# A change to a kernel

A Trainium2 kernel in raw Bass. Each change is traced through the code before it is run; then its result is given, and at the end why.

## The inputs

From the reference program:

~~~python
D_MODEL = 2048
BATCH = 1
SEQ = 256
DEPTH = 2
MIX_WIDTH = D_MODEL
EPS = 1e-6
LRU_WIDTH = MIX_WIDTH // 2
LRU_BLOCKS = 8
LRU_BLOCK_W = LRU_WIDTH // LRU_BLOCKS
CONV_W = 4
LRU_C = 8.0
MLSTM_WIDTH = MIX_WIDTH // 2
MLSTM_HEADS = 4
MLSTM_DV = MLSTM_WIDTH // MLSTM_HEADS
MLSTM_DK = MLSTM_DV // 2
MLSTM_QK = MLSTM_HEADS * MLSTM_DK
MLSTM_CHUNK = 128
AB_IN = 2 * LRU_WIDTH + 2 * MLSTM_QK + 2 * MLSTM_WIDTH + 2 * MLSTM_HEADS
SB_HEADS = 16
SB_HEAD_DIM = MIX_WIDTH // SB_HEADS
SB_BLOCK = 128
FFN_HIDDEN = ((8 * D_MODEL // 3 + 255) // 256) * 256
kernel_name = "hybrid_rglru_mlstm_stickbreaking_adaln"
_drawn_inputs = setup_inputs
def setup_inputs(seed: int = 0) -> dict:
    key = jax.random.key(seed)
    ks = jax.random.split(key, 24)
    f32 = jnp.float32
    ne, no = (DEPTH + 1) // 2, DEPTH // 2
    def nrm(k, shape, scale):
        return jax.random.normal(k, shape, f32) * scale
    u = jax.random.uniform(ks[13], (ne, LRU_WIDTH), f32, 0.9, 0.999)
    mlstm_gate_b = jnp.stack([nrm(ks[14], (ne, MLSTM_HEADS), 0.1),
                              jax.random.uniform(ks[15], (ne, MLSTM_HEADS), f32, 3.0, 6.0)], axis=1)
    return {
        "x": nrm(ks[0], (BATCH, SEQ, D_MODEL), 1.0),
        "c": nrm(ks[1], (BATCH, D_MODEL), 1.0),
        "ada_w": nrm(ks[2], (DEPTH, 2, D_MODEL, 3 * D_MODEL), 0.5 * D_MODEL ** -0.5),
        "ada_b": nrm(ks[3], (DEPTH, 2, 3 * D_MODEL), 0.02),
        "norm_g": 1.0 + nrm(ks[4], (DEPTH, 2, D_MODEL), 0.02),
        "final_g": 1.0 + nrm(ks[5], (D_MODEL,), 0.02),
        "ffn_w1": nrm(ks[6], (DEPTH, D_MODEL, FFN_HIDDEN), D_MODEL ** -0.5),
        "ffn_w3": nrm(ks[7], (DEPTH, D_MODEL, FFN_HIDDEN), D_MODEL ** -0.5),
        "ffn_w2": nrm(ks[8], (DEPTH, FFN_HIDDEN, D_MODEL), FFN_HIDDEN ** -0.5),
        "ab_w_in": nrm(ks[9], (ne, D_MODEL, AB_IN), D_MODEL ** -0.5),
        "ab_w_out": nrm(ks[10], (ne, MIX_WIDTH, D_MODEL), MIX_WIDTH ** -0.5),
        "lru_conv_w": nrm(ks[11], (ne, CONV_W, LRU_WIDTH), CONV_W ** -0.5),
        "lru_conv_b": nrm(ks[12], (ne, LRU_WIDTH), 0.02),
        "lru_gate_w": nrm(ks[16], (ne, 2, LRU_BLOCKS, LRU_BLOCK_W, LRU_BLOCK_W), LRU_BLOCK_W ** -0.5),
        "lru_gate_b": nrm(ks[17], (ne, 2, LRU_WIDTH), 0.02),
        "lru_lambda": jnp.log(u) - jnp.log1p(-u),
        "mlstm_gate_b": mlstm_gate_b,
        "mlstm_norm_g": 1.0 + nrm(ks[18], (ne, MLSTM_WIDTH), 0.02),
        "sb_w_qkv": nrm(ks[19], (no, D_MODEL, 3 * SB_HEADS * SB_HEAD_DIM), D_MODEL ** -0.5),
        "sb_w_out": nrm(ks[20], (no, SB_HEADS * SB_HEAD_DIM, D_MODEL), (SB_HEADS * SB_HEAD_DIM) ** -0.5),
    }
def setup_inputs(seed=0):
    import zlib
    import numpy as np
    out = dict(_drawn_inputs(seed))
    spreads = {}
    factors = {'norm_g': 4.498,
     'final_g': 7.544,
     'lru_conv_b': 8.0,
     'lru_gate_b': 8.0,
     'mlstm_norm_g': 27.36}
    for name, (base, spread) in spreads.items():
        noise = np.random.default_rng([zlib.crc32(name.encode()), seed]).standard_normal(out[name].shape)
        drawn = base * np.exp(spread * noise) if base else spread * noise
        out[name] = __import__('jax').numpy.asarray(drawn.astype(out[name].dtype))
    for name, factor in factors.items():
        out[name] = (out[name] * factor).astype(out[name].dtype)
    return out
~~~

## The kernel

This version passes the check below. Parts that the changes do not touch are left out, as marked.

~~~python
from contextlib import ExitStack
import concourse.bass as bass
from concourse import mybir
ALU = mybir.AluOpType
ACT = mybir.ActivationFunctionType
AX = mybir.AxisListType
F32 = mybir.dt.float32
F32R = mybir.dt.float32r
P = 128
T = 256
D = 2048
KT = D // P
FFN = 5632
FT = FFN // P
EPS = 1e-6
HM = 4
# ... lines 17 to 19 left out
LT = 8
LRU_C = 8.0
GROUPS = [16, 16, 12]
CH = 4
HALF = D // 2
HK = KT // 2
NEVER = -1e30
CREDIT = 4
EARLY = 2 * KT
# ... lines 29 to 32 left out
FFN_BODIES = sum(UP) + DOWN * len(GROUPS)
IN0 = 0
OUT0 = IN0 + 6
FFN0 = OUT0 + DOWN
IN1 = FFN0 + FFN_BODIES
OUT1 = IN1 + 12
FFN1 = OUT1 + DOWN
BODIES = FFN1 + FFN_BODIES
# ... lines 41 to 47 stand in the diff
            body(i + first, kind, q, i + i0, i * (units // 2) + pair, units)
    def ffn(first, layer):
# ... lines 50 to 67 left out
        else:
            for q in range(2):
                group(q, q * (UP[0] + DOWN) + 40, 2)
            bodies(b, UP[2], up, 64, 2, q=2)
            bodies(b + UP[2], 2, down + "short", 70, 2, q=2)
# ... lines 73 to 84 stand in the diff
    body(OUT0 + 3, "out0", 0, 3, 39, 2)
    between("norm", 1)
    ffn(FFN0, 0)
    between("norm", 2)
    body(IN1, "q", 0, 0, 72, 2, True)
# ... lines 90 to 99 stand in the diff
    bodies(OUT1 + 1, DOWN - 1, "out1", 85, 2, i0=1)
    between("norm", 3)
    ffn(FFN1, 1)
# ... lines 103 to 108 stand in the diff
    return units >= 0 or s < 2
def bass_trunk(nc, xT, c_row, wts, ada, ada_b, norm_g, wgate, conv, lru_w, lru_b, lam, gate_b, mnorm_g, out):
    with ExitStack() as ctx:
        def sb(name, shape, dt=F32):
            return ctx.enter_context(nc.sbuf_tensor(name, shape, dt))
        def sem(name):
# ... lines 115 to 125 stand in the diff
        cact = sb("cact", [P, D])
        work = sb("work", [P, 34, T])
# ... lines 128 to 141 left out
        convw = sb("convw", [P, LT, 5])
        lrub = sb("lrub", [P, 2, LT])
        lamb = sb("lamb", [P, LT])
        lamt = sb("lamt", [P, 4, LT])
        lruc = sb("lruc", [P, 2, LT])
        mng = sb("mng", [P, 8])
        gb = sb("gb", [HM, 2])
# ... lines 149 to 154 stand in the diff
            unit_done mod_added c_ready consts_ready pick_ready
            square_step variance_ready std_ready rstd_ready rstd_spread slope_ready scaled_ready
            hn_high_ready hn_ready final_ready
            silu_ready hidden_product hidden_high hidden_ready
# ... lines 159 to 173 stand in the diff
            return flat(work[:, bass.ds(i, 1), :])
        vtok = [flat(work[:, 16 + 4 * j:20 + 4 * j, :]) for j in range(2)]
        m_weight = flat(work[:, 24:27, :])[:, 0:T + P]
        m_score = flat(work[:, 24:27, :])[:, T + P:2 * (T + P)]
        m_floor = work[:, 27, :]
# ... lines 179 to 184 stand in the diff
        def s_tmp(w):
            return flat(work[:, 22 + 3 * w:25 + 3 * w, :]).rearrange("p (h n) -> p h n", h=2)
# ... lines 187 to 200 left out
        def unit_place(u):
            slot = (u + 2) % 4
# ... lines 203 to 213 stand in the diff
        @block.sync
        def _(sp):
# ... lines 216 to 228 stand in the diff
                        sp.wait_ge(S["unit_done"], pair * 2 + u + 1)
                        sp.dma_start(adaw[:, u % 2, :], ada[bass.ds(pair * 2 + u, 1), :, :].rearrange("a p n -> p (a n)"))\
                          .then_inc(ada_loaded[u % 2], 16)
            def between(name, c):
                if name == "prologue":
                    for k in range(KT):
                        for u in (2 * k, 2 * k + 1):
                            place, loaded, reused = unit_place(u)
                            if reused:
                                sp.wait_ge(S["unit_done"], u - 4 + 3)
                            sp.dma_start(place, ada[u, :, :]).then_inc(loaded, 16)
                        if k == 0:
                            for q in range(4):
                                sp.dma_start(x[:, 4 * q:4 * q + 4, :], xT[:, 4 * q:4 * q + 4, :]).then_inc(x_loaded[q], 16)
                        if k >= 3:
                            sp.wait_ge(S["start_done"], k - 2)
                        place, loaded = start_place(k)
                        sp.dma_start(place, wts[k, :, :]).then_inc(loaded, 16)
                    for s in range(CH):
                        if s < 2:
                            sp.wait_ge(S["start_done"], KT - 2 + s)
# ... lines 250 to 255 stand in the diff
                        sp.dma_start(out[:, 4 * j:4 * j + 4, :], x[:, 4 * j:4 * j + 4, :]).then_inc(S["stored"], 16)
                    sp.wait_ge(S["stored"], 64)
            run_stream(sp, body, between)
        @block.gpsimd
        def _(pool):
# ... lines 261 to 290 left out
            def between(name, c):
                if name == "norm":
                    squares(c)
                elif name == "scores":
                    for w in range(2):
                        pool.wait_ge(S["s_softplus"], c * 2 + w + 1)
                        for h in range(2):
                            for block in (slice(0, P), slice(T, T + P)):
                                m = s_soft(w)[:, h, block]
                                pool.affine_select(out=m, in_=m, compare_op=ALU.is_gt, fill=0.0, base=0,
                                                   pattern=[[1, P]], channel_multiplier=-1).then_inc(S["s_masked"], 1)
# ... lines 302 to 306 left out
            between("norm", 4)
        @block.scalar
        def _(act):
# ... lines 310 to 327 stand in the diff
                        dst = work_tile(i * tiles + (first + s))
                        act.activation(dst, ps[:, s, T:2 * T], ACT.Copy, scale=factor)\
                           .then_inc(S["half_stored"], 1)
# ... lines 331 to 338 stand in the diff
                act.wait_ge(S["variance_ready"], i + 1)
                act.activation(rstd[:, :], ps[:, 7, 0:2], ACT.Sqrt, scale=1.0 / D, bias=epsb[:, 0:1]).then_inc(S["std_ready"], 1)
# ... lines 341 to 345 left out
            def between(name, c):
# ... lines 347 to 355 left out
                elif name == "prologue":
# ... lines 357 to 364 left out
                    for k in range(KT):
                        if k == CONST_STEP:
                            act.wait_ge(S["lam_abs"], 1)
                            act.activation(lamt[:, 1, :], lamt[:, 0, :], ACT.Exp, scale=-1.0).then_inc(S["lam_exp"], 1)
                        act.wait_ge(S["start_scaled"], k + 1)
                        act.activation(hn_full[:, k, :], hn_full[:, k, :], ACT.Identity, bias=mod_vec(0)[:, k:k + 1])\
                           .then_inc(S["start_ready"], 1)
                    for b in range(4):
# ... lines 373 to 378 stand in the diff
                    act.activation(row(2), row(2), ACT.Ln, bias=ones[0:HM, 0:1]).then_inc(S["forget_log"], 1)
                elif name == "head":
# ... lines 381 to 391 left out
                    if c:
                        act.wait_ge(S["m_normed"], c)
                        act.activation(m_square, work[:, c - 1:c + 4:4, :], ACT.Square).then_inc(S["m_squared"], 1)
                elif name == "head_roots":
# ... lines 396 to 444 stand in the diff
                        act.activation(s_tmp(w), ps[:, 4 + 2 * w:6 + 2 * w, 0:T + P], ACT.Abs).then_inc(S["s_abs"], 1)
                        act.wait_ge(S["s_abs"], c * 2 + w + 1)
                        act.activation(s_tmp(w), s_tmp(w), ACT.Exp, scale=-1.0).then_inc(S["s_exp1"], 1)
                        act.wait_ge(S["s_exp1"], c * 2 + w + 1)
                        act.activation(s_tmp(w), s_tmp(w), ACT.Ln, bias=ones[:, 0:1]).then_inc(S["s_log"], 1)
# ... lines 450 to 460 left out
        def _(dve):
# ... lines 462 to 466 left out
            def split(n, s):
                for h in range(2):
                    dve.wait_ge(S["high_ready"], n * 8 + 2 * s + h + 1)
                    half = (2 * s + h) % 4
                    dve.tensor_tensor(wlow[:, half, :], raw[:, s, h * HALF:(h + 1) * HALF], whigh[:, half, :].bitcast(F32),
                                      ALU.subtract).then_inc(S["low_ready"], 1)
            def add_unit(place, u, first):
                if u == 0 and first is not None:
                    dve.wait_ge(S["mod_added"], first)
                dve.tensor_tensor_reduce(out=place, in0=place, in1=cact[:, :], scale=1.0, scalar=0.0, op0=ALU.mult,
                                         op1=ALU.add, accum_out=dots[:, u:u + 1]).then_inc(S["unit_done"], 1)
            def add_to_mod(first, units):
                dve.wait_ge(S["unit_done"], first + units + 2)
                columns = mod[:, bass.ds(first, units)]
# ... lines 481 to 487 stand in the diff
            def sum_halves(dst, s):
                dve.tensor_reduce(dst, halves_sum(s), AX.X, ALU.add).then_inc(S["chunks_evicted"], 1)
            def update_x(n, s, kind, q, i):
# ... lines 491 to 493 left out
                gate = mod[:, bass.ds(i * CH + (s + (3 * norm + 2) * KT), 1)]
                dve.wait_ge(S["mod_added"], units_count(3 * norm + 2))
                tmp = work[:, 8 + s, :]
                xm = x[:, m, :].rearrange("p a t -> p (a t)")
# ... lines 498 to 513 stand in the diff
                        dve.scalar_tensor_tensor(dst, ps[:, s, 0:T], factor, dst, ALU.mult, ALU.add).then_inc(S["chunks_evicted"], 1)
                    elif kind == "vs":
                        if s < 2:
                            dve.wait_ge(S["chunks_evicted"], n * CH + s + CREDIT)
                            dve.sem_inc(S["chunks_evicted"], 1)
                        elif s == 3:
                            for j in range(2):
                                dve.tensor_copy(s_vtok[:, j, :], ps[:, 2 + j, :]).then_inc(S["chunks_evicted"], 1)
                    elif kind[:2] == "up":
# ... lines 523 to 526 left out
                        else:
# ... lines 528 to 541 left out
                            dve.tensor_tensor(low, work[:, 6 + j, :], high.bitcast(F32), ALU.subtract).then_inc(S["hidden_ready"], 1)
                    else:
                        update_x(n, s, kind.replace("short", ""), q, i)
                        if update_first and units >= 0:
# ... lines 546 to 553 stand in the diff
                dve.wait_ge(S["small_loaded"], 16 * 6)
                dve.scalar_tensor_tensor(lamt[:, 0, :], lamb[:, :], -1.0, lamb[:, :], ALU.mult, ALU.max).then_inc(S["lam_abs"], 1)
                dve.tensor_scalar(lrub[:, :, :], lrub[:, :, :], 0.5, None, ALU.mult)
# ... lines 557 to 599 left out
            def between(name, c):
                if name == "start":
                    dve.sem_inc(S["unit_done"], 2)
                    dve.sem_inc(S["low_ready"], OUT0 * 8)
# ... lines 604 to 663 left out
                elif name == "head":
# ... lines 665 to 679 left out
                    if 0 < c < HM:
                        dve.wait_ge(S["m_squared"], c)
# ... lines 682 to 746 stand in the diff
                        dve.wait_ge(S["s_log"], c * 2 + w + 1)
                        dve.scalar_tensor_tensor(s_soft(w), z, 0.0, s_tmp(w), ALU.max, ALU.add).then_inc(S["s_softplus"], 1)
                elif name in ("values", "last_values"):
# ... lines 750 to 756 left out
        def _(pe):
            def fresh_half(n, kind):
                src = mid if kind[:3] == "out" else hn
                norm = {"up0": 0, "q": 1, "up1": 2}.get(kind)
                pe.wait_ge(S["chunks_evicted"], n * CH + 2)
# ... lines 762 to 767 stand in the diff
                            between("sums", 3)
                        elif kk == 12:
                            between("values", 3)
                        pe.wait_ge(S["s_low"], kk // 2 + 1 + 2)
# ... lines 772 to 774 left out
                    for s in range(2):
                        half = 2 * s + kk // HK
# ... lines 777 to 782 left out
            def tokens_body(n, kind, inner):
                for s in range(CH):
                    for h in range(2):
                        pe.wait_ge(S["low_ready"], n * 8 + 2 * s + h + 1)
                        half = (2 * s + h) % 4
                        for j in range(2):
                            tok = slice(j * P, j * P + P)
                            if s == 0 and h == 0:
                                pe.wait_ge(S["chunks_evicted"], n * CH + 3 + j)
                            for k in range(2):
                                kk = 4 * s + 2 * h + k
                                w = slice(k * 512, k * 512 + 512)
                                for first, a, b in ((kk == 0, 0, whigh), (False, 0, wlow), (False, 1, whigh)):
# ... lines 796 to 803 stand in the diff
                    pe.wait_ge(weight_loaded[s], weight_count(n, s))
# ... lines 805 to 812 stand in the diff
                pe.wait_ge(loaded, k // 3 * 16 + 16)
                for t in range(8):
                    ins = pe.matmul(ps[:, t // 2, t % 2 * T:t % 2 * T + T], place[:, t * P:t * P + P], hn_full[:, k, :],
# ... lines 816 to 826 left out
            def body(n, kind, q, i, pair, units, fresh=False, inner={}):
# ... lines 828 to 835 left out
                for s in range(2 if fresh else 0, CH):
                    pe.wait_ge(S["chunks_evicted"], n * CH + s + 1)
                    for h in range(2):
                        pe.wait_ge(S["low_ready"], n * 8 + 2 * s + h + 1)
                        half = (2 * s + h) % 4
                        for k in range(min(HK, kts - h * HK)):
# ... lines 842 to 850 left out
                            ins = pe.matmul(ps[:, s, :], whigh[:, half, w], src[:, kk, :, :], start=kk == 0, stop=kk == kts - 1,
                                            skip_group_check=True)
                            if k % 2 == 0:
# ... lines 854 to 861 stand in the diff
                if name == "start":
                    pe.sem_inc(S["halves_multiplied"], CREDIT)
                elif name == "prologue":
                    pe.wait_ge(S["consts_ready"], 5)
                    pe.wait_ge(S["squares_added"], 3)
                    for m in range(4):
                        ins = pe.matmul(ps[:, 7, 0:T], ones[:, :], start_squares[:, m, :], start=m == 0, stop=m == 3)
# ... lines 869 to 927 left out
                elif name == "head_roots":
# ... lines 929 to 933 left out
                    for v in range(2):
                        ins = pe.matmul(ps[0:HM, 4, 0:T], pick[:, 3, :], m_square[:, v, :], start=False, stop=v == 1,
                                        skip_group_check=True)
                    ins.then_inc(S["m_meansq"], 1)
                elif name == "mlstm_out":
                    pe.wait_ge(S["m_rstd_rows"], 1)
                    for h in range(HM):
                        ins = pe.matmul(ps[:, 4 + h // 2, h % 2 * T:h % 2 * T + T], head_row(h), row(6), start=True, stop=True)
# ... lines 942 to 956 stand in the diff
                    for w in range(2):
                        for h in (2 * w, 2 * w + 1):
                            q, k = work[:, h, :], work[:, 4 + h, :]
                            pe.matmul(ps[:, 4 + h, 0:T], k[:, 0:P], q, start=True, stop=False, skip_group_check=True)
                            ins = pe.matmul(ps[:, 4 + h, T:T + P], k[:, P:T], q[:, P:T], start=False, stop=False,
# ... lines 962 to 998 left out
    wts = np.zeros((KT + BODIES * CH, P, D), w_in.dtype)
# ... lines 1000 to 1004 left out
        first = 0
# ... lines 1006 to 1028 left out
    ada = ada_w.reshape(4, D, 3 * D).transpose(0, 2, 1).reshape(12, KT, P, D)
# ... lines 1030 to 1052 left out
~~~

## The check

Each version is built for the chip and then run in the instruction-level simulator with its race detector on. The run must end, and the outputs must be finite and agree with the reference within bounds. A version can fail by a data race, a semaphore race, a deadlock, NaN or inf, wrong values, a read of memory that it has not written, or a refusal by the build. The simulator fills memory that was never written with NaN and refuses most reads of bytes that still belong to an earlier tile.

## Change 1, to the kernel above

~~~diff
--- before.py
+++ after.py
@@ -41,7 +41,10 @@
 LAST_UPDATE = [None, OUT0, FFN0 + FFN_BODIES - DOWN, OUT1, BODIES - DOWN]
 UPDATES = {"out0": 0, "down0": KT, "out1": KT * 4, "down1": KT * 5}
 STORED = {"q": (0, 0, 0, 8, float(DH) ** -0.5), "k": (4, 0, 4, 8, 1.0)}
-FULL = {"o": 8, "x_branch": 16, "y_branch": 24}
+FULL = ("o", "x_branch", "y_branch")
+FULL_UNITS = (1, 2, 1, 2, 2, 2, 1, 2, 1, 2, 1, 2, 1, 1, 1, 1, 1, 1, 2, 1, 2, 2, 1, 1)
+FULL_RING = 6
+FULL_LOADS = 7
 def run_stream(eng, body, between):
     def bodies(first, count, kind, pair=0, units=0, q=0, i0=0):
         with eng.Fori(0, count) as i:
@@ -73,12 +76,15 @@
             bodies(b + UP[2] + 2, DOWN - 2, down + "short", q=2, i0=2)
     between("start", None)
     between("prologue", None)
-    body(IN0, "o", 0, 0, 16, 6, inner={0: ("gate_sums", None), 1: ("gate_rows", None), 3: ("head", 0)})
-    body(IN0 + 1, "o", 0, 1, 19, 6, inner={1: ("head", 1), 3: ("head", 2)})
-    body(IN0 + 2, "x_branch", 0, 0, 22, 6, inner={0: ("head", 3), 2: ("head", 4), 3: ("head_roots", None)})
-    body(IN0 + 3, "x_branch", 0, 1, 25, 6, inner={1: ("mlstm_out", None), 3: ("conv", None)})
-    body(IN0 + 4, "y_branch", 0, 0, 28, 6, inner={1: ("lru", 0), 3: ("lru_out", 0)})
-    body(IN0 + 5, "y_branch", 0, 1, 31, 4, inner={0: ("lru", 1), 3: ("lru_out", 1)})
+    body(IN0, "o", 0, 0, 16, 6, inner={0: [("gate_sums", None)], 1: [("gate_rows", None)], 3: [("head", 0)]})
+    body(IN0 + 1, "o", 0, 1, 19, 7, inner={1: [("head", 1)], 3: [("head", 2)]})
+    body(IN0 + 2, "x_branch", 0, 0, 22, 6, inner={0: [("conv", 0)], 1: [("head", 3), ("conv", 1)], 2: [("conv", 2)],
+                                                  3: [("head", 4), ("conv", 3)]})
+    body(IN0 + 3, "x_branch", 0, 1, 25, 4, inner={0: [("lru", 0), ("conv", 4)], 1: [("head_roots", None), ("conv", 5)],
+                                                  2: [("lru", 1), ("conv", 6)], 3: [("mlstm_out", None), ("conv", 7)]})
+    body(IN0 + 4, "y_branch", 0, 0, 28, 5, inner={0: [("mlstm_low", None), ("lru", 2), ("lru_out", 0)], 1: [("lru_out", 1)],
+                                                  2: [("lru", 3), ("lru_out", 2)], 3: [("lru_out", 3)]})
+    body(IN0 + 5, "y_branch", 0, 1, 31, 6, inner={s: [("lru_out", 4 + s)] for s in range(CH)})
     body(OUT0, "out0", 0, 0, 33, 4, True)
     body(OUT0 + 1, "out0", 0, 1, 35, 4)
     body(OUT0 + 2, "out0", 0, 2, 37, 4)
@@ -90,10 +96,10 @@
     body(IN1 + 1, "k", 0, 0, 73, 2)
     with eng.Fori(0, 3) as g:
         b = g * 3 + (IN1 + 2)
-        body(b, "vs", 0, g, g * 3 + 74, 2, inner={1: ("scores", g)})
-        body(b + 1, "q", 0, g + 1, g * 3 + 75, 2, inner={1: ("sums", g)})
-        body(b + 2, "k", 0, g + 1, g * 3 + 76, 2, inner={1: ("values", g)})
-    body(IN1 + 11, "vs", 0, 3, 83, 2, inner={1: ("scores", 3)})
+        body(b, "vs", 0, g, g * 3 + 74, 2, inner={1: [("scores", g)]})
+        body(b + 1, "q", 0, g + 1, g * 3 + 75, 2, inner={1: [("sums", g)]})
+        body(b + 2, "k", 0, g + 1, g * 3 + 76, 2, inner={1: [("values", g)]})
+    body(IN1 + 11, "vs", 0, 3, 83, 2, inner={1: [("scores", 3)]})
     between("last_sums", 3)
     between("last_values", 3)
     body(OUT1, "out1", 0, 0, 84, 2, True)
@@ -103,6 +109,9 @@
     between("norm", 4)
 def split_lead(n, s):
     return n + (s + 2) // CH, (s + 2) % CH
+def full_units(slot):
+    first = EARLY + sum(FULL_UNITS[:slot])
+    return range(first, first + FULL_UNITS[slot])
 def splits_ahead(n, s, kind, units):
     if kind in FULL:
         return split_lead(n, s)[0] == OUT0
@@ -115,11 +124,15 @@
             return ctx.enter_context(nc.semaphore(name))
         ps = ctx.enter_context(nc.psum_tensor("ps", [P, 8, 512], F32))
         x = sb("x", [P, KT, T])
-        with nc.sbuf_tensor("hn_full", [P, KT, T], F32) as hn_full:
+        with nc.sbuf_tensor("hn_full", [P, KT, T], F32) as hn_full, nc.sbuf_tensor("lru_space", [P, KT, T], F32) as lru_space:
             pass
         hn = sb("hn", [P, KT, 2, T], F32R)
+        with nc.sbuf_tensor("mid_space", [P, KT, 2, T], F32) as mid_space:
+            pass
         mid = sb("mid", [P, KT, 2, T], F32R)
         raw = sb("raw", [P, CH, D])
+        with nc.sbuf_tensor("adaw_more", [P, FULL_RING - 2, D], F32) as adaw_more:
+            pass
         whigh = sb("whigh", [P, 4, HALF], F32R)
         wlow = sb("wlow", [P, 4, HALF], F32R)
         adaw = sb("adaw", [P, 2, D])
@@ -149,6 +162,7 @@
         gcol = sb("gcol", [P, 2, HM])
         weight_loaded = [sem(f"weight_loaded{s}") for s in range(CH)]
         ada_loaded = [sem(f"ada_loaded{s}") for s in range(2)]
+        more_loaded = [sem(f"more_loaded{s}") for s in range(FULL_RING - 2)]
         names = """c_loaded norm_consts_loaded small_loaded lru_w_loaded stored
             extra_loaded x_squared squares_added start_scaled start_ready start_done qk_summed v_summed v_stored
             high_ready low_ready halves_multiplied chunks_evicted half_added half_stored
@@ -159,15 +173,15 @@
             lam_abs lam_exp lam_ready
             gates_summed gate_halves gate_rows forget_abs forget_exp forget_log
             decay_rows gate_cols gate_cols_read m_scores_raw m_weights m_scored m_products m_floor_ready m_den_abs m_normed
-            m_squared m_square_summed m_meansq m_roots m_rstd_rows m_rstd_spread o_ready m_gated m_out m_high
-            conv_scaled conv_tap conv_ready lru_gates_ready lru_tanh lru_decay lru_a_ready lru_in_gated lru_root_in
-            lru_roots lru_in lru_state gelu_ready lru_out lru_high mixer_low
+            m_squared m_square_summed m_meansq m_roots m_rstd_rows m_rstd_spread m_gated m_out m_high
+            conv_tap conv_ready lru_gates_ready lru_tanh lru_decay lru_a_ready lru_in_gated lru_root_in
+            lru_roots lru_in lru_state lru_out lru_high mixer_low
                         s_scores s_abs s_exp1 s_log s_softplus s_masked s_logits s_probs
             s_out s_high s_low dve_chain pool_chain""".split()
         S = {n: sem(n) for n in names}
         x_loaded = [sem(f"x_loaded{q}") for q in range(4)]
-        QK, XC, X, Y = (work[:, i:i + 8, :] for i in (0, 8, 16, 24))
-        GW = QK
+        O, X, Y = (work[:, i:i + 8, :] for i in (8, 16, 24))
+        GW, XC = lru_space[:, 0:8, :], lru_space[:, 8:16, :]
         def flat(ap):
             return ap.rearrange("p a t -> p (a t)")
         def work_tile(i):
@@ -179,6 +193,9 @@
         m_square = work[:, 28:30, :]
         def m_square_sum(h):
             return head2_squares[:, :] if h == 2 else work[:, 30 + h, :]
+        def lru_gates(n):
+            bank = n % 2 * 2
+            return ps[:, bank, T:2 * T], ps[:, bank + 1, T:2 * T]
         s_vtok = flat(work[:, 12:16, :]).rearrange("p (j n) -> p j n", j=2)
         def s_soft(w):
             return flat(work[:, 16 + 3 * w:19 + 3 * w, :]).rearrange("p (h n) -> p h n", h=2)
@@ -203,11 +220,18 @@
             if slot < 2:
                 return adaw[:, slot, :], ada_loaded[slot], u // 4
             return raw[:, slot, :], weight_loaded[slot], u // 4
+        def full_place(u):
+            k = u - EARLY
+            slot = k % FULL_RING if k < 5 * FULL_RING + 2 else k % 2
+            if slot < 2:
+                return adaw[:, slot, :], ada_loaded[slot], EARLY_LOADS + (k // FULL_RING if k < 5 * FULL_RING + 2 else FULL_LOADS - 1)
+            return adaw_more[:, slot - 2, :], more_loaded[slot - 2], k // FULL_RING
         def start_place(k):
             slot = (k + 2) % 3
             return (extra, S["extra_loaded"]) if slot == 2 else (raw[:, slot, :], weight_loaded[slot])
         EARLY_LOADS = EARLY // 4
         START_LOADS = KT // 3
+        ADA_LOADS = EARLY_LOADS + FULL_LOADS - (EARLY + sum(FULL_UNITS)) // 2
         def weight_count(n, s):
             return (n + (EARLY_LOADS if s >= 2 else START_LOADS)) * 16 + 16
         block = ctx.enter_context(nc.Block())
@@ -216,13 +240,31 @@
             sp.dma_start(cact[:, :], c_row.to_broadcast([P, D])).then_inc(S["c_loaded"], 16)
             sp.dma_start(mod[:, :], ada_b).then_inc(S["norm_consts_loaded"], 16)
             sp.dma_start(gains[:, :, :], norm_g).then_inc(S["norm_consts_loaded"], 16)
+            def load_unit(u):
+                place, loaded, _ = full_place(u)
+                k = u - EARLY
+                if k < 2 or k >= 5 * FULL_RING + 2:
+                    sp.wait_ge(S["unit_done"], u - 2 + 3)
+                elif k >= FULL_RING:
+                    sp.wait_ge(S["unit_done"], u - FULL_RING + 3)
+                sp.dma_start(place, ada[u, :, :]).then_inc(loaded, 16)
+            def full_body(n):
+                for s in range(CH):
+                    sp.wait_ge(S["halves_multiplied"], n * 8 + 2 * s + 2 + CREDIT)
+                    sp.dma_start(raw[:, s, :], wts[n * CH + s + CH + KT, :, :]).then_inc(weight_loaded[s], 16)
+                    for u in full_units(n * CH + s):
+                        ahead = u + FULL_RING
+                        if ahead < EARLY + 5 * FULL_RING + 2:
+                            load_unit(ahead)
+                    if n * CH + s == 21:
+                        for u in range(EARLY + 5 * FULL_RING + 2, EARLY + sum(FULL_UNITS)):
+                            load_unit(u)
             def body(n, kind, q, i, pair, units, fresh=False, inner={}):
+                if kind in FULL:
+                    return full_body(n)
                 for s in range(CH):
                     if units >= 0:
-                        if kind in FULL:
-                            sp.wait_ge(S["halves_multiplied"], n * 8 + 2 * s + 2 + CREDIT)
-                        else:
-                            sp.wait_ge(S["low_ready"], n * 8 + 2 * s + 2)
+                        sp.wait_ge(S["low_ready"], n * 8 + 2 * s + 2)
                         sp.dma_start(raw[:, s, :], wts[bass.ds(n * CH + s + CH + KT, 1), :, :].rearrange("a p n -> p (a n)"))\
                           .then_inc(weight_loaded[s], 16)
                     for u in range(s * units // CH, (s + 1) * units // CH):
@@ -250,6 +292,8 @@
                         else:
                             sp.wait_ge(S["unit_done"], EARLY - 4 + (s - 2) + 3)
                         sp.dma_start(raw[:, s, :], wts[KT + s, :, :]).then_inc(weight_loaded[s], 16)
+                    for u in range(EARLY, EARLY + FULL_RING):
+                        load_unit(u)
                 if name == "norm" and c == 4:
                     for j in range(4):
                         sp.wait_ge(S["final_ready"], 4 * j + 4)
@@ -310,18 +354,38 @@
             def split(n, s):
                 act.wait_ge(weight_loaded[s], weight_count(n, s))
                 for h in range(2):
-                    if not (isinstance(n, int) and n == OUT0 and s < 2):
+                    if isinstance(n, int) and n == OUT0 and s < 2:
+                        act.wait_ge(S["unit_done"], EARLY + 5 * FULL_RING + 2)
+                    else:
                         act.wait_ge(S["halves_multiplied"], n * 8 + 2 * s + h + 1)
                     act.activation(whigh[:, (2 * s + h) % 4, :], raw[:, s, h * HALF:(h + 1) * HALF], ACT.Copy)\
                        .then_inc(S["high_ready"], 1)
+            def full_body(n, kind, i, inner):
+                for s in range(CH):
+                    if splits_ahead(n, s, kind, 0):
+                        split(*split_lead(n, s))
+                    m = 4 * i + s
+                    chunk = ps[:, s, 0:T]
+                    if (kind, m) == ("x_branch", 3):
+                        between(*inner[s][0])
+                    act.wait_ge(S["halves_multiplied"], n * 8 + 2 * s + 2 + CREDIT)
+                    if kind == "o":
+                        act.activation(O[:, m, :], chunk, ACT.Tanh, scale=0.5).then_inc(S["chunks_evicted"], 1)
+                    elif kind == "x_branch":
+                        act.activation(X[:, m, :], chunk, ACT.Copy)
+                        act.activation(XC[:, m, :], chunk, ACT.Identity, scale=convw[:, m, 3:4], bias=convw[:, m, 4:5])\
+                           .then_inc(S["chunks_evicted"], 1)
+                    else:
+                        act.activation(Y[:, m, :], chunk, ACT.Gelu_apprx_tanh).then_inc(S["chunks_evicted"], 1)
+                    for stage in inner.get(s, ()):
+                        if stage != ("head", 4):
+                            between(*stage)
             def body(n, kind, q, i, pair, units, fresh=False, inner={}):
+                if kind in FULL:
+                    return full_body(n, kind, i, inner)
                 for s in range(CH):
                     if splits_ahead(n, s, kind, units):
                         split(*split_lead(n, s))
-                    if kind in FULL:
-                        act.wait_ge(S["halves_multiplied"], n * 8 + 2 * s + 2 + CREDIT)
-                        act.activation(work[:, FULL[kind] + 4 * i + s, :], ps[:, s, 0:T], ACT.Copy)\
-                           .then_inc(S["chunks_evicted"], 1)
                     if kind in STORED:
                         first, tiles, number, numbers, factor = STORED[kind]
                         act.wait_ge(S["halves_multiplied"], n * 8 + 2 * s + 2 + CREDIT)
@@ -331,8 +395,8 @@
                     if kind[:2] == "up" and s % 2:
                         act.wait_ge(S["chunks_evicted"], n * CH + s + CREDIT)
                         act.activation(work[:, 2 + s // 2, :], work[:, s // 2, :], ACT.Silu).then_inc(S["silu_ready"], 1)
-                    if s in inner:
-                        between(*inner[s])
+                    for stage in inner.get(s, ()):
+                        between(*stage)
             def norm(i):
                 act.wait_ge(S["consts_ready"], 5)
                 act.activation(warm[:, :], epsb[:, :], ACT.Sqrt)
@@ -373,6 +437,7 @@
                         act.wait_ge(S["qk_summed"], b + 1)
                         act.activation(flat(work[:, 2 * b:2 * b + 2, :]), ps[:, b, :], ACT.Copy).then_inc(S["chunks_evicted"], 1)
                 elif name == "gate_rows":
+                    act.dma_start(flat(GW), lru_w).then_inc(S["lru_w_loaded"], 16)
                     act.wait_ge(S["forget_abs"], 1)
                     act.activation(row(2), row(1), ACT.Exp, scale=-1.0).then_inc(S["forget_exp"], 1)
                     act.wait_ge(S["forget_exp"], 1)
@@ -396,49 +461,33 @@
                     act.wait_ge(S["m_meansq"], 1)
                     act.activation(row(6), ps[0:HM, 4, 0:T], ACT.Sqrt, scale=1.0 / DV, bias=epsb[0:HM, 0:1])\
                        .then_inc(S["m_roots"], 1)
-                elif name == "mlstm_out":
-                    act.wait_ge(S["chunks_evicted"], (IN0 + 2) * CH + CREDIT)
-                    act.activation(flat(XC), flat(XC), ACT.Tanh, scale=0.5).then_inc(S["o_ready"], 1)
-                    act.wait_ge(S["m_gated"], 2)
-                    act.dma_start(flat(GW), lru_w).then_inc(S["lru_w_loaded"], 16)
+                elif name == "mlstm_low":
                     for j in range(0, 8, 4):
                         act.wait_ge(S["m_out"], j + 4)
-                        act.activation(mid[:, j:j + 4, 0, :], XC[:, j:j + 4, :], ACT.Copy).then_inc(S["m_high"], 1)
-                elif name == "conv":
-                    act.wait_ge(S["mixer_low"], 2)
-                    act.wait_ge(S["chunks_evicted"], (IN0 + 4) * CH + CREDIT)
-                    for n in range(LT):
-                        act.activation(XC[:, n, :], X[:, n, :], ACT.Identity, scale=convw[:, n, 3:4],
-                                       bias=convw[:, n, 4:5]).then_inc(S["conv_scaled"], 1)
+                        act.activation(mid[:, j:j + 4, 0, :], O[:, j:j + 4, :], ACT.Copy).then_inc(S["m_high"], 1)
                 elif name == "lru":
                     act.wait_ge(S["lam_ready"], 1)
-                    for n in range(4 * c, 4 * c + 4):
-                        bank, a = ps[:, 4 + n % 4, :], X[:, n, :]
+                    for n in (2 * c, 2 * c + 1):
+                        r, u = lru_gates(n)
+                        a = X[:, n, :]
                         act.wait_ge(S["lru_gates_ready"], n + 1)
-                        act.activation(bank[:, 0:T], bank[:, 0:T], ACT.Tanh, scale=0.5,
-                                       bias=lrub[:, 0, n:n + 1]).then_inc(S["lru_tanh"], 1)
-                        act.activation(bank[:, T:2 * T], bank[:, T:2 * T], ACT.Tanh, scale=0.5,
-                                       bias=lrub[:, 1, n:n + 1])
+                        act.activation(r, r, ACT.Tanh, scale=0.5, bias=lrub[:, 0, n:n + 1]).then_inc(S["lru_tanh"], 1)
+                        act.activation(u, u, ACT.Tanh, scale=0.5, bias=lrub[:, 1, n:n + 1])
                         act.wait_ge(S["lru_tanh"], n + 1)
-                        act.activation(a, bank[:, 0:T], ACT.Exp, scale=lruc[:, 0, n:n + 1],
-                                       bias=lruc[:, 0, n:n + 1]).then_inc(S["lru_decay"], 1)
+                        act.activation(a, r, ACT.Exp, scale=lruc[:, 0, n:n + 1], bias=lruc[:, 0, n:n + 1])\
+                           .then_inc(S["lru_decay"], 1)
                         act.wait_ge(S["lru_decay"], n + 1)
-                        act.activation(bank[:, 0:T], bank[:, 0:T], ACT.Tanh, scale=lruc[:, 1, n:n + 1],
-                                       bias=lruc[:, 1, n:n + 1])
+                        act.activation(r, r, ACT.Tanh, scale=lruc[:, 1, n:n + 1], bias=lruc[:, 1, n:n + 1])
                         if n >= 2:
                             act.wait_ge(S["lru_root_in"], n - 1)
-                        act.activation(work[:, 32 + n % 2, :], a, ACT.Square).then_inc(S["lru_a_ready"], 1)
-                    for n in range(4 * c, 4 * c + 4):
-                        root = ps[:, 4 + n % 4, 0:T]
+                        act.activation(mid_space[:, KT - 1, n % 2, :], a, ACT.Square).then_inc(S["lru_a_ready"], 1)
+                    for n in (2 * c, 2 * c + 1):
+                        r, u = lru_gates(n)
                         act.wait_ge(S["lru_root_in"], n + 1)
-                        act.activation(root, root, ACT.Sqrt).then_inc(S["lru_roots"], 1)
+                        act.activation(r, r, ACT.Sqrt).then_inc(S["lru_roots"], 1)
                 elif name == "lru_out":
-                    y = flat(Y[:, 4 * c:4 * c + 4, :])
-                    act.wait_ge(S["chunks_evicted"], (IN0 + 5 + c) * CH + CREDIT)
-                    act.activation(y, y, ACT.Gelu_apprx_tanh).then_inc(S["gelu_ready"], 1)
-                    for n in range(4 * c, 4 * c + 4):
-                        act.wait_ge(S["lru_out"], n + 1)
-                        act.activation(mid[:, 8 + n, 0, :], Y[:, n, :], ACT.Copy).then_inc(S["lru_high"], 1)
+                    act.wait_ge(S["lru_out"], c + 1)
+                    act.activation(mid[:, 8 + c, 0, :], Y[:, c, :], ACT.Copy).then_inc(S["lru_high"], 1)
                 elif name == "scores":
                     for w in range(2):
                         act.wait_ge(S["s_scores"], c * 2 + w + 1)
@@ -481,7 +530,7 @@
                 dve.tensor_tensor(columns, columns, dots[:, 0:units], ALU.add).then_inc(S["mod_added"], units)
             def units_of(pair, units, s):
                 for u in range(s * units // CH, (s + 1) * units // CH):
-                    dve.wait_ge(ada_loaded[u % 2], (pair + (u // 2 - EARLY // 2 + EARLY_LOADS)) * 16 + 16)
+                    dve.wait_ge(ada_loaded[u % 2], (pair + (u // 2 + ADA_LOADS)) * 16 + 16)
                     add_unit(adaw[:, u % 2, :], u, pair * 2)
             def halves_sum(s):
                 return ps[:, s, :].rearrange("p (h t) -> p t h", h=2)
@@ -498,16 +547,27 @@
                 dve.scalar_tensor_tensor(tmp, ps[:, s, 0:T], gate, xm, ALU.mult, ALU.add).then_inc(S["half_added"], 1)
                 dve.wait_ge(S["half_added"], count + 1)
                 dve.scalar_tensor_tensor(xm, ps[:, s, T:2 * T], gate, tmp, ALU.mult, ALU.add).then_inc(S["chunks_evicted"], 1)
+            def full_body(n, kind, inner):
+                first = full_units(n * CH)[0]
+                for s in range(CH):
+                    if splits_ahead(n, s, kind, 0):
+                        split(*split_lead(n, s))
+                    for u in full_units(n * CH + s):
+                        place, loaded, reused = full_place(u)
+                        dve.wait_ge(loaded, reused * 16 + 16)
+                        add_unit(place, u - first, first)
+                    for stage in inner.get(s, ()):
+                        between(*stage)
+                add_to_mod(first, full_units(n * CH + CH - 1)[-1] + 1 - first)
             def body(n, kind, q, i, pair, units, fresh=False, inner={}):
+                if kind in FULL:
+                    return full_body(n, kind, inner)
                 for s in range(CH):
                     update_first = s == CH - 1 and kind[:3] in ("out", "dow")
                     if not update_first and splits_ahead(n, s, kind, units):
                         split(*split_lead(n, s))
-                    if kind not in FULL:
-                        dve.wait_ge(S["halves_multiplied"], n * 8 + 2 * s + 2 + CREDIT)
-                    if kind in FULL:
-                        pass
-                    elif kind in STORED:
+                    dve.wait_ge(S["halves_multiplied"], n * 8 + 2 * s + 2 + CREDIT)
+                    if kind in STORED:
                         first, tiles, number, numbers, factor = STORED[kind]
                         dst = work_tile(i * tiles + (first + s))
                         dve.wait_ge(S["half_stored"], i * numbers + (number + s + 1))
@@ -546,8 +606,8 @@
                             split(*split_lead(n, s))
                     if kind[:2] != "up":
                         units_of(pair, units, s)
-                    if s in inner:
-                        between(*inner[s])
+                    for stage in inner.get(s, ()):
+                        between(*stage)
                 if units > 0:
                     add_to_mod(pair * 2, units)
             def mixer_constants():
@@ -682,65 +742,61 @@
                         dve.tensor_tensor(m_square_sum(c - 1), m_square[:, 0, :], m_square[:, 1, :], ALU.add)\
                            .then_inc(S["m_square_summed"], 1)
                 elif name == "head_roots":
+                    dve.wait_ge(S["chunks_evicted"], (IN0 + 1) * CH + CH + CREDIT)
+                    dve.wait_ge(S["m_normed"], HM)
+                    for v in range(2):
+                        o = O[:, v:8:2, :]
+                        dve.scalar_tensor_tensor(o, o, 1.0, work[:, 4 * v:4 * v + 4, :], ALU.add, ALU.mult)\
+                           .then_inc(S["m_gated"], 1)
                     dve.wait_ge(S["m_roots"], 1)
                     dve.reciprocal(row(6), row(6)).then_inc(S["m_rstd_rows"], 1)
                 elif name == "mlstm_out":
-                    dve.wait_ge(S["o_ready"], 1)
-                    dve.wait_ge(S["m_normed"], HM)
-                    for v in range(2):
-                        o = XC[:, v:8:2, :]
-                        dve.scalar_tensor_tensor(o, o, 1.0, work[:, 4 * v:4 * v + 4, :], ALU.add, ALU.mult)\
-                           .then_inc(S["m_gated"], 1)
-                    def low_part(j):
-                        dve.wait_ge(S["m_high"], j // 4 + 1)
-                        dve.tensor_tensor(mid[:, j:j + 4, 1, :], XC[:, j:j + 4, :], mid[:, j:j + 4, 0, :].bitcast(F32), ALU.subtract)\
-                           .then_inc(S["mixer_low"], 1)
                     dve.wait_ge(S["m_rstd_spread"], 1)
                     dve.wait_ge(S["m_gated"], 2)
                     for j in range(8):
-                        dve.scalar_tensor_tensor(XC[:, j, :], XC[:, j, :], mng[:, j:j + 1],
+                        dve.scalar_tensor_tensor(O[:, j, :], O[:, j, :], mng[:, j:j + 1],
                                                  ps[:, 4 + j // 4, j // 2 % 2 * T:j // 2 % 2 * T + T],
                                                  ALU.mult, ALU.mult).then_inc(S["m_out"], 1)
-                    low_part(0)
-                    low_part(4)
+                elif name == "mlstm_low":
+                    for j in range(0, 8, 4):
+                        dve.wait_ge(S["m_high"], j // 4 + 1)
+                        dve.tensor_tensor(mid[:, j:j + 4, 1, :], O[:, j:j + 4, :], mid[:, j:j + 4, 0, :].bitcast(F32), ALU.subtract)\
+                           .then_inc(S["mixer_low"], 1)
                 elif name == "conv":
+                    n = c
+                    dve.wait_ge(S["chunks_evicted"], (IN0 + 2) * CH + n + 1 + CREDIT)
                     for back in (1, 2, 3):
-                        for n in range(LT):
-                            if back == 1:
-                                dve.wait_ge(S["conv_scaled"], n + 1)
-                            else:
-                                dve.wait_ge(S["conv_tap"], (back - 2) * LT + n + 1)
-                            dve.scalar_tensor_tensor(XC[:, n, back:T], X[:, n, 0:T - back], convw[:, n, 3 - back:4 - back],
-                                                     XC[:, n, back:T], ALU.mult, ALU.add)\
-                               .then_inc(S["conv_ready" if back == 3 else "conv_tap"], 1)
+                        if back > 1:
+                            dve.wait_ge(S["conv_tap"], n * 2 + back - 1)
+                        dve.scalar_tensor_tensor(XC[:, n, back:T], X[:, n, 0:T - back], convw[:, n, 3 - back:4 - back],
+                                                 XC[:, n, back:T], ALU.mult, ALU.add)\
+                           .then_inc(S["conv_ready" if back == 3 else "conv_tap"], 1)
                 elif name == "lru":
-                    half = range(4 * c, 4 * c + 4)
-                    for n in half:
-                        bank = ps[:, 4 + n % 4, :]
+                    pair = (2 * c, 2 * c + 1)
+                    for n in pair:
+                        r, u = lru_gates(n)
                         dve.wait_ge(S["lru_a_ready"], n + 1)
-                        dve.scalar_tensor_tensor(XC[:, n, :], bank[:, T:2 * T], 1.0, XC[:, n, :], ALU.add, ALU.mult)\
+                        dve.scalar_tensor_tensor(XC[:, n, :], u, 1.0, XC[:, n, :], ALU.add, ALU.mult)\
                            .then_inc(S["lru_in_gated"], 1)
-                        dve.scalar_tensor_tensor(bank[:, 0:T], work[:, 32 + n % 2, :], 1.0, bank[:, 0:T], ALU.add, ALU.mult)\
+                        dve.scalar_tensor_tensor(r, mid_space[:, KT - 1, n % 2, :], 1.0, r, ALU.add, ALU.mult)\
                            .then_inc(S["lru_root_in"], 1)
-                    for n in half:
+                    for n in pair:
                         dve.wait_ge(S["lru_roots"], n + 1)
                         dve.wait_ge(S["lru_in_gated"], n + 1)
-                        dve.scalar_tensor_tensor(XC[:, n, :], ps[:, 4 + n % 4, 0:T], 0.5, XC[:, n, :], ALU.mult, ALU.mult)\
+                        dve.scalar_tensor_tensor(XC[:, n, :], lru_gates(n)[0], 0.5, XC[:, n, :], ALU.mult, ALU.mult)\
                            .then_inc(S["lru_in"], 1)
-                    for n in half:
+                    for n in pair:
                         dve.wait_ge(S["lru_in"], n + 1)
                         dve.tensor_tensor_scan(XC[:, n, :], X[:, n, :], XC[:, n, :], 0.0, ALU.mult, ALU.add)\
                            .then_inc(S["lru_state"], 1)
                 elif name == "lru_out":
-                    dve.wait_ge(S["gelu_ready"], c + 1)
-                    dve.wait_ge(S["lru_state"], 4 * c + 4)
-                    for n in range(4 * c, 4 * c + 5):
-                        if n < 4 * c + 4:
-                            dve.tensor_tensor(Y[:, n, :], Y[:, n, :], XC[:, n, :], ALU.mult).then_inc(S["lru_out"], 1)
-                        if n > 4 * c:
-                            dve.wait_ge(S["lru_high"], n)
-                            dve.tensor_tensor(mid[:, 7 + n, 1, :], Y[:, n - 1, :], mid[:, 7 + n, 0, :].bitcast(F32), ALU.subtract)\
-                               .then_inc(S["mixer_low"], 1)
+                    dve.wait_ge(S["chunks_evicted"], (IN0 + 4) * CH + c + 1 + CREDIT)
+                    dve.wait_ge(S["lru_state"], c + 1)
+                    dve.tensor_tensor(Y[:, c, :], Y[:, c, :], XC[:, c, :], ALU.mult).then_inc(S["lru_out"], 1)
+                    for n in (c - 1, c) if c == LT - 1 else (c - 1,) if c else ():
+                        dve.wait_ge(S["lru_high"], n + 1)
+                        dve.tensor_tensor(mid[:, 8 + n, 1, :], Y[:, n, :], mid[:, 8 + n, 0, :].bitcast(F32), ALU.subtract)\
+                           .then_inc(S["mixer_low"], 1)
                 elif name == "scores":
                     for w in range(2):
                         z = ps[:, 4 + 2 * w:6 + 2 * w, 0:T + P]
@@ -762,6 +818,8 @@
                 pe.wait_ge(S["low_ready"], n * 8 + 4)
                 for kk in range(KT):
                     if kind == "out0":
+                        if kk == 0:
+                            pe.wait_ge(S["lru_in"], LT)
                         pe.wait_ge(S["mixer_low"], kk // 4 + 1 if kk < 8 else kk - 8 + 3)
                     elif kind == "out1":
                         if kk == 6:
@@ -796,8 +854,8 @@
                                     ins = pe.matmul(ps[:, 2 + j, :], hn[:, kk, a, tok], b[:, half, w], start=first,
                                                     stop=kk == KT - 1 and a == 1, skip_group_check=True)
                         ins.then_inc(S["halves_multiplied"], 1)
-                    if s in inner:
-                        between(*inner[s])
+                    for stage in inner.get(s, ()):
+                        between(*stage)
             def full_body(n, inner):
                 for s in range(CH):
                     pe.wait_ge(S["chunks_evicted"], n * CH + s + 1)
@@ -805,8 +863,8 @@
                     for k in range(KT):
                         ins = pe.matmul(ps[:, s, 0:T], raw[:, s, k * P:k * P + P], hn_full[:, k, :], start=k == 0, stop=k == KT - 1)
                     ins.then_inc(S["halves_multiplied"], 2)
-                    if s in inner:
-                        between(*inner[s])
+                    for stage in inner.get(s, ()):
+                        between(*stage)
             def start_tile(k):
                 pe.wait_ge(S["start_ready"], k + 1)
                 place, loaded = start_place(k)
@@ -854,8 +912,8 @@
                                 pe.matmul(ps[:, s, T:2 * T], wlow[:, half, w], src[:, kk, 0, :], start=False, stop=False,
                                           skip_group_check=True)
                         ins.then_inc(S["halves_multiplied"], 1)
-                    if s in inner:
-                        between(*inner[s])
+                    for stage in inner.get(s, ()):
+                        between(*stage)
             def head_row(h):
                 return ident[0:HM, h:h + 1].to_broadcast([HM, P])
             def between(name, c):
@@ -942,15 +1000,14 @@
                     ins.then_inc(S["m_rstd_spread"], 1)
                 elif name == "lru":
                     pe.wait_ge(S["lru_w_loaded"], 16)
-                    pe.wait_ge(S["m_out"], 8)
                     gw = flat(GW).rearrange("p (g n e) -> p g n e", g=2, n=LT)
-                    for n in range(4 * c, 4 * c + 4):
+                    if c:
+                        pe.wait_ge(S["lru_in"], 2 * c)
+                    for n in (2 * c, 2 * c + 1):
                         pe.wait_ge(S["conv_ready"], n + 1)
-                        if c:
-                            pe.wait_ge(S["lru_in"], n - 3)
-                        pe.matmul(ps[:, 4 + n % 4, 0:T], gw[:, 0, n, :], XC[:, n, :], start=True, stop=True)
-                        pe.matmul(ps[:, 4 + n % 4, T:2 * T], gw[:, 1, n, :], XC[:, n, :], start=True, stop=True)\
-                          .then_inc(S["lru_gates_ready"], 1)
+                        for g, gate in enumerate(lru_gates(n)):
+                            ins = pe.matmul(gate, gw[:, g, n, :], XC[:, n, :], start=True, stop=True)
+                        ins.then_inc(S["lru_gates_ready"], 1)
                 elif name == "scores":
                     pe.wait_ge(S["chunks_evicted"], (c * 3 + (IN1 + 2)) * CH + CREDIT)
                     pe.wait_ge(S["s_low"], c * 2 + 2)
~~~

### Trace

1. Hunks in order.
- Constants: `FULL` becomes a tuple; `FULL_UNITS` (24 slots), `FULL_RING = 6`, `FULL_LOADS = 7`.
- `run_stream`: inner stages become lists. Conv is per chunk, lru per pair, and all overlap the FULL bodies.
- Buffers: `lru_space` (second half of `hn`), `mid_space` (over `mid`), `adaw_more` (over `whigh`/`wlow`), four `more_loaded` semaphores. `O`, `GW`, `XC` are re-homed; `lru_gates` sits in columns T:2T of banks 0..3.
- sync: `load_unit` and `full_body`, six units ahead.
- scalar: evictions apply Tanh, conv scale and Gelu; a `unit_done` wait precedes the first OUT0 splits; the GW load moves to `gate_rows`; lru squares move to `mid_space`.
- vector: `full_body`, conv, lru pairs, `mlstm_low`, `lru_out` per tile.
- tensor: lru gates in banks 0..3; an added `lru_in` wait before out0.

2. Unit counts. The groups of `FULL_UNITS` are 6, 7, 6, 4, 5, 6, in all 34, so units 32..65. The pairs follow: 16, 19, 22.5, 25.5 and so on are not used by `full_body`, which takes `full_units`. The next ordinary body starts at pair 33, unit 66. This agrees.

3. Ring. k=0..31 use slot k%6; k=32 and 33 use slots 0 and 1. Slot 0 receives k=0,6,...,30,32: seven loads after the eight early ones. The last waits for (8+6)*16+16 = 240. `ADA_LOADS` = 8+7-33 = -18, so pair 33 waits for (33-18)*16+16 = 256, the sixteenth load. For reuse, u=32 waits `unit_done` 33, which is unit 30 done (30+3), the previous user of `adaw[:, 0]`. k=6 waits for k=0; k=32 waits for k=30. These close.

4. Does the ring deadlock at its end? Slot 21 holds units 62 and 63, and sync at slot 21 loads 64 and 65 after `unit_done` 65 and 66, meaning units 62 and 63. Vector reaches 64 only in slot 22, after its split there. Scalar's split waits `unit_done` 64, unit 61, already done. No cycle.

5. Does `adaw_more` collide with the splits? It is 4*2048*4 = 32 KiB, and `whigh` plus `wlow` are 16+16 KiB. Its last unit is k=29, u=61, whose completion makes `unit_done` 64, exactly the wait `EARLY + 5 * FULL_RING + 2`. Low halves follow the high ones. Closed. Where `extra` and `start_squares` live is left out.

6. `dots` must now hold seven columns. Its shape is left out; no finding.

7. Are work tiles overwritten early? Head h's v tokens are tiles 16+h and 20+h. X[0] and X[1] follow scalar's `head` 2 (`m_normed` 2); X[2] follows `head` 3. X[3] follows `between(*inner[s][0])`, which is `head` 4 and waits `m_normed` 4. Y[0] comes a body later still. Tensor runs `head` 4 after its own s=3 matmul, which needs the previous body's bank 3 eviction and its weights, so no cycle appears.

8. Conv. Scalar writes X[n], then XC[n], then increments `chunks_evicted`. Vector's conv 0 waits 2*4+0+1+4 = 13, chunk (2,0). Taps wait n*2+1, then n*2+2. `convw` is loaded: scalar passed `lam_abs`, which follows `small_loaded` 96.

9. Lru data. Gates n use r = `ps[:, bank, T:2 * T]` and u = `ps[:, bank + 1, T:2 * T]`, with bank 0 for even n and 2 for odd n. For c=1 tensor waits `lru_in` 2, so both earlier pairs of gates have been consumed. The square buffer `mid_space[:, 15, n % 2]` is reused after `lru_root_in` n-1. The final `lru_in` 8 precedes out0's writes to T:2T. By bytes these close. By has_written also: the main group of a bank is complete before gates with `start=True` clear its bits.

10. By bank, however? In body 3, s=0, tensor does:
`pe.matmul(ps[:, s, 0:T], raw[:, s, ...], hn_full...)` into bank 0, increments `halves_multiplied`, then runs `("lru", 0)`. Its waits are `lru_w_loaded` 16 and `conv_ready` 1, then 2; with c=0 there is no `lru_in` wait. The gate matmul of n=0 then writes bank 0, columns 256..511.

Meanwhile scalar, released by the same `halves_multiplied`, runs `act.activation(X[:, m, :], chunk, ACT.Copy)` and the Identity from `chunk = ps[:, s, 0:T]`, bank 0. Nothing makes the gate matmul wait for `chunks_evicted` of chunk (3,0): `conv_ready` 1 and 2 cover only chunks (2,0) and (2,1). Both span all 128 partitions, so a tensor write and a scalar read of one bank are unordered.

The Trainium skill's page "PSUM — Partial Sum Buffer" states that two engines in the same bank and quadrant at once raise PSUM_COLLISION even on disjoint columns, and that the hardware neither stalls nor arbitrates.

11. Is this isolated? Gate n=1 writes banks 2 and 3 with no wait for chunks (2,2) and (2,3). Next, in s=1, tensor waits `chunks_evicted` 3*4+1+1 = 14, chunk (2,1), and writes bank 1 columns 0:T. Scalar's `act.activation(u, u, ACT.Tanh...)` and vector's read of u for n=0 work on bank 1 columns T:2T. That main matmul has no wait on `lru_in_gated`. The same recurs for lru 1, 2 and 3.

12. How likely is real overlap? At body 3, conv 0 and 1 are a body old, so tensor usually passes at once while scalar is beginning two evictions of the same bank. The removed lru used banks 4..7, apart from the main groups in 0..3, so the separation that had prevented this is gone.

13. Remaining order. `mixer_low` counts 1 and 2 from `mlstm_low`, then 3..10 in tile order; out0 waits kk//4+1, then kk-8+3. `lru_out` 7 handles n=6 and 7. `O` is complete before gating: 1*4+4+4 = 12. These close.

14. Weighing: ring, aliases, counts and byte-level ordering hold. The one fault is the unordered sharing of PSUM banks 0..3 between tensor and scalar or vector, first met in body 3 at s=0. If only overlapping bytes counted, the version would pass; as a bank conflict it counts as a data race. The forecast is a data race by bank conflict, with real doubt on how finely conflicts are detected.

Verdict before the run: it fails with a data race (chance of passing: 45 in 100).

### Result

The version failed with a data race.

~~~text
PsumBankConflict: PSUM bank conflict (core 0): PE WRITE(ps) and the earlier Activation READ(ps) both use PSUM bank 2, partitions 0-31, and nothing orders them: the earlier instruction is Activation instruction #68 and engine PE is only synchronized with Activation instructions through #66.
Prior Instruction I-1827 : ACT Activation out=[dt.float32@lru_space_set+2560:[[4096, 128], [1, 256]]] in=[dt.float32@ps_set+1024:[[4096, 128], [1, 256]], dt.float32@convw_set+14:[[40, 128], [1, 1]], dt.float32@convw_set+13:[[40, 128], [1, 1]], 0] func=ActivationFunctionType.Identity  update:S[chunks_evicted]++1
Current Instruction I-7512 :  PE Matmult wait:S[conv_ready]>=2 out=[dt.float32@ps_set+1280:[[4096, 128], [1, 256]]] in=[dt.float32@lru_space_set+2304:[[4096, 128], [1, 256]], dt.float32@lru_space_set+128:[[4096, 128], [1, 128]]] start_tensor_calc=True stop_tensor_calc=True tile_size=(128, 128) tile_position=(0, 0) 
~~~

## Trying a fix

Step 11 found it: `ps_set+1280` is bank 2, columns 256..511, gate n=1's r. Activation #68 reads chunk (2,2) there from `ps_set+1024`, while `conv_ready` 2 orders tensor only through #66. `lru_gates` needs banks apart from the main groups; only one pair is live.

~~~diff
--- before.py
+++ after.py
@@ -195,6 +195,6 @@
             return head2_squares[:, :] if h == 2 else work[:, 30 + h, :]
         def lru_gates(n):
-            bank = n % 2 * 2
-            return ps[:, bank, T:2 * T], ps[:, bank + 1, T:2 * T]
+            bank = 6 + n % 2
+            return ps[:, bank, 0:T], ps[:, bank, T:2 * T]
         s_vtok = flat(work[:, 12:16, :]).rearrange("p (j n) -> p j n", j=2)
         def s_soft(w):
@@ -1004,4 +1004,6 @@
                     if c:
                         pe.wait_ge(S["lru_in"], 2 * c)
+                    else:
+                        pe.wait_ge(S["m_squared"], HM)
                     for n in (2 * c, 2 * c + 1):
                         pe.wait_ge(S["conv_ready"], n + 1)
~~~

Banks 6 and 7 are apart from the chunks in 0..3 and from the printed `head_roots` and `mlstm_out` banks 4 and 5. `lru_in` 2c frees them between pairs; `m_squared` 4, issued in scalar's `head` 4, follows `m_normed` 4 and so likely every head's reads. That wait closes no printed cycle. The risks are a left-out use of bank 6 or 7 and a fault elsewhere in the change, such as the earlier GW load, hidden until now. Chance of passing: 76 in 100.

The patched version passed the check.

The pass confirms that the chunk groups in banks 0 to 3 no longer conflict with the gates; the patched version was not run on a chip. The move to banks 6 and 7 cures the fault and keeps the per-pair gates. The `m_squared` wait was not tested alone. That it covers every head's reads is a guess at left-out lines, and it gives up starting gates n=0 and 1 before scalar's `head` 4.

## Why change 1 failed

The rule that decides is one of bank and quadrant, stated by the message and by the Trainium skill's PSUM page: columns 0:T and T:2T share no byte, yet accesses by two engines still have to be ordered. That page measures a collision error and wrong read data even for disjoint columns, so a chip would be harmed whenever the accesses coincide (not run). Before the change the gates stood in banks 4 to 7, away from the main groups.

The trace in hindsight. The forecast was right. Step 11 names the reported pair: "Gate n=1 writes banks 2 and 3 with no wait for chunks (2,2) and (2,3)". Step 10 found the rule through bank 0, a pair the message does not name. There the scalar eviction of chunk (3,0) is also unordered with gate n=0.

Recounted, one clause is wrong: step 1 lists `O` as re-homed, but the o chunks stay in `work[:, 8:16, :]`, where `FULL` had already put them under the name `XC`. Nothing later rests on it. Step 12's "tensor usually passes at once" is a guess at timing. Step 5's `extra` and step 6's `dots` rested on left-out lines; the patched version's pass reports no fault there.

The result settles step 14's doubt: the checker goes by bank, not by bytes. The second hazard of step 11, a main matmul in bank 1 against readers of gate u, is absent from the patched version, whose gates sit in banks 6 and 7.

To carry over. When a change puts a second use into spare columns of a PSUM bank, check that every engine's access to that bank and quadrant is ordered with the other engines' accesses of the other use, since between two engines disjoint columns do not help.
